# A change to a kernel

A Trainium2 kernel in raw Bass. Each change is traced through the code before it is run; then its result is given, and at the end why.

## The inputs

From the reference program:

~~~python
D_MODEL = 2048
BATCH = 1
SEQ = 256
DEPTH = 1
DEC_BATCH = 8
DEC_SEQ = 8
PAST_LEN = 1024
PAGE_SIZE = 128
N_HEADS = 16
HEAD_DIM = 64
KV_HEADS = 4
NSA_WIDTH = N_HEADS * HEAD_DIM
KV_WIDTH = KV_HEADS * HEAD_DIM
ROT_DIM = HEAD_DIM // 4
ROPE_THETA = 500000.0
L_CMP = 32
STRIDE = 16
CMP_R = L_CMP // STRIDE
CMP_HIDDEN = 128
L_SEL = 64
SEL_RATIO = L_SEL // STRIDE
SEL_INNER = (L_SEL - L_CMP) // STRIDE + 1
TOP_N = 16
WINDOW = 512
WIN_QB = 128
SEL_QB = 32
SGU_WIDTH = D_MODEL // 2
SGU_GROUPS = 8
SGU_GROUP_DIM = SGU_WIDTH // SGU_GROUPS
CHUNK = 128
MIX_WIDTH = NSA_WIDTH + SGU_WIDTH
IN_COLS = NSA_WIDTH + 6 * KV_WIDTH + 3 * N_HEADS + 2 * SGU_WIDTH
N_MEM = 256
MEM_HEADS = 4
MEM_HEAD_DIM = 128
MEM_WIDTH = MEM_HEADS * MEM_HEAD_DIM
N_GROUPS = 4
EXPERTS_PER_GROUP = 4
N_EXPERTS = N_GROUPS * EXPERTS_PER_GROUP
TOP_K_IN_GROUP = 2
EXPERT_FF = 512
EPS = 1e-6
NEG_INF = -1e30
BIG = 1e9
kernel_name = 'nsa_gmlp_hybrid_step'
~~~

The reference program's inputs, by name, type and shape:

~~~text
x_prompt: float32 [1, 256, 2048]
x_sample: float32 [8, 8, 2048]
cache_cmp_k: float32 [1, 80, 128, 4, 64]
cache_cmp_v: float32 [1, 80, 128, 4, 64]
cache_sel_k: float32 [1, 80, 128, 4, 64]
cache_sel_v: float32 [1, 80, 128, 4, 64]
cache_win_k: float32 [1, 8, 512, 4, 64]
cache_win_v: float32 [1, 8, 512, 4, 64]
cache_mem_k: float32 [1, 8, 256, 4, 128]
cache_mem_v: float32 [1, 8, 256, 4, 128]
page_table: int32 [8, 8]
mem_prompt: float32 [1, 256, 2048]
w_in: float32 [1, 2048, 4656]
g_attn_norm: float32 [1, 2048]
pe_cmp_k: float32 [1, 32, 64]
w_cmp_k1: float32 [1, 2048, 128]
w_cmp_k2: float32 [1, 128, 64]
pe_cmp_v: float32 [1, 32, 64]
w_cmp_v1: float32 [1, 2048, 128]
w_cmp_v2: float32 [1, 128, 64]
g_sgu_v: float32 [1, 1024]
w_sgu: float32 [1, 8, 128, 128]
b_sgu: float32 [1, 8, 128]
g_nsa_out: float32 [1, 1024]
g_sgu_out: float32 [1, 1024]
w_out: float32 [1, 2048, 2048]
g_mem_norm: float32 [1, 2048]
g_mem_src: float32 [1, 2048]
w_mem_q: float32 [1, 2048, 512]
w_mem_k: float32 [1, 2048, 512]
w_mem_v: float32 [1, 2048, 512]
w_mem_o: float32 [1, 512, 2048]
g_moe_norm: float32 [1, 2048]
w_router_group: float32 [1, 2048, 4]
w_router_expert: float32 [1, 2048, 16]
w_exp_gate: float32 [1, 16, 2048, 512]
w_exp_up: float32 [1, 16, 2048, 512]
w_exp_down: float32 [1, 16, 512, 2048]
g_final: float32 [2048]
~~~

## The kernel

This version passes the check below. Parts that the changes do not touch are left out, as marked.

~~~python
from contextlib import ExitStack, contextmanager
import concourse.bass as bass
import numpy as np
from concourse import mybir
F32 = mybir.dt.float32
I32 = mybir.dt.int32
ALU = mybir.AluOpType
ACT = mybir.ActivationFunctionType
AX = mybir.AxisListType.X
D = 2048
P = 128
KC = D // P
SEQ = 256
NB = 8
NT = 8
NS = NB * NT
# ... lines 17 to 19 left out
NH = 16
HD = 64
NG = 4
NJ = NH // NG
KVW = NG * HD
ROT = 16
STRIDE = 16
CH = 128
# ... lines 28 to 30 left out
NCP = NSUBP - 1
STRIDE_ROWS = PAGE // STRIDE
LSEL = 64
NBLK = PAST // LSEL
WIN = 512
SW = 1024
SG = 8
IN_COLS = 4656
NMEM = 256
MH = 4
MD = 128
MW = MH * MD
NE = 16
FF = 512
EPS = 1e-6
# ... lines 46 to 53 stand in the diff
    p = np.arange(P)
    rows = np.zeros((TILES, P))
    rows[0], rows[1] = p, P + p
    rows[2] = PAST + p % NT
    freqs = np.float32(500000.0) ** (-np.arange(ROT // 2, dtype=np.float32) / np.float32(ROT // 2))
    ang = rows.astype(np.float32)[:, :, None] * freqs[None, None, :].astype(np.float32)
# ... lines 60 to 85 left out
        "first": np.tile(4.0 - np.arange(4), (P, 1)),
        "tile_over": np.tile(np.array([-1.0, NS, 2 * NS, 3 * NS, 4 * NS]), (P, 1)),
        "before": np.tile((np.arange(NE)[None, :] < np.arange(NE)[:, None]).reshape(1, -1) * 1.0, (P, 1)),
# ... lines 89 to 105 left out
        self.sem, self.n, self.turn, self.eng = sem, 0, 0, None
    def on(self, eng):
        self.eng = eng
        return self
    def link(self, ins):
        self.n += 1
        ins.then_inc(self.sem, 1)
        self.eng.wait_ge(self.sem, self.turn + self.n)
    @contextmanager
    def loop(self, i, turns, per):
        start, self.turn = self.n, i * per
        yield
        assert self.n - start == per, self.n - start
        self.n, self.turn = start + turns * per, 0
def trunk(nc, A, out, scratch, const_at):
    top = ExitStack()
    with top:
        def sb(scope, name, shape, dt=F32):
            return scope.enter_context(nc.sbuf_tensor(name, shape, dt))
        kept_sems, phase_sems = [], []
        def sem(name, keep=False):
            handle = nc.alloc_semaphore(name=name)
            (kept_sems if keep else phase_sems).append(handle)
            return handle
# ... lines 130 to 133 left out
        bank2 = [top.enter_context(nc.psum_tensor(f"bank2_{i}", [P, 1024], F32)) for i in range(4)]
        bank = [bank2[i // 2][:, 512 * (i % 2):512 * (i % 2) + 512] for i in range(8)]
# ... lines 136 to 143 left out
        ident = cst("ident")
        gain_attn = sb(top, "gain_attn", [P, KC])
# ... lines 146 to 149 left out
        mem_kT = sb(top, "mem_kT", [P, MH, NMEM])
        mem_kv = sb(top, "mem_kv", [P, 2, 2 * MW])
        window_out = sem("window_out", True)
# ... lines 153 to 155 left out
            def _(sp):
                sp.dma_start(const[:, :], A["const"]).then_inc(const_loaded, 16)
                for dst, src in ((gain_attn, "g_attn_norm"), (gain_src, "g_mem_src"), (gain_mem, "g_mem_norm"),
                                 (gain_moe, "g_moe_norm")):
                    sp.dma_start(dst[:, :], A[src][0].rearrange("(p c) -> p c", c=KC)).then_inc(const_loaded, 16)
                sp.dma_start(gain_mix[0:64, :], A["g_nsa_out"][0].rearrange("(p c) -> p c", c=KC)).then_inc(const_loaded, 16)
                sp.dma_start(gain_mix[64:128, :], A["g_sgu_out"][0].rearrange("(p c) -> p c", c=KC)).then_inc(const_loaded, 16)
                sp.wait_ge(const_loaded, 16 * 7)
        cmp_rows = sb(top, "cmp_rows", [P, NB // 2], I32)
# ... lines 165 to 170 left out
                def _(sp):
                    sp.dma_start(pages_T[:, :], A["page_table"].rearrange("(i u) n -> (u n) i", u=2), allow_slow_non_contiguous=True).then_inc(pages_in, 16)
                @block.vector
                def _(dve):
                    dve.wait_ge(pages_in, 16)
                    dve.tensor_copy(pages_f[:, :], pages_T[:, :]).then_inc(pages_cast, 1)
                    dve.wait_ge(pages_spread, 1)
                    dve.tensor_scalar(cmp_rows[:, :], bank[7][:, 0:NB // 2], float(STRIDE_ROWS), cst("row_of"), ALU.mult, ALU.add).then_inc(rows_known, 1)
                @block.tensor
                def _(pe):
                    pe.wait_ge(pages_cast, 1)
                    pe.matmul(bank[7][:, 0:NB // 2], cst("page_of")[0:2 * NPG, :], pages_f[:, :], start=True, stop=True).then_inc(pages_spread, 1)
        def norm_transpose(tag, tiles, segs, stores=(), ahead=(), last=()):
# ... lines 184 to 187 left out
            with ExitStack() as scope:
# ... lines 189 to 193 left out
                def _(act):
                    for i, (src, _, _, loaded) in enumerate(tiles):
                        if loaded:
                            act.wait_ge(*loaded)
                        for j, (a, b) in enumerate(segs):
# ... lines 199 to 201 left out
                            act.activation(junk, src[:, a:b], ACT.Square,
                                           accum_out=ms[:, k:k + 1]).then_inc(squared, 1)
                    act.wait_ge(scaled, 1)
                    act.activation(ms[:, :], ms[:, :], ACT.Sqrt).then_inc(rooted, 1)
                @block.vector
                def _(dve):
                    own = dve_steps.on(dve)
                    dve.wait_ge(squared, n * ns)
                    dve.tensor_scalar(ms[:, :], ms[:, :], 1.0 / width, EPS, ALU.mult, ALU.add).then_inc(scaled, 1)
                    dve.wait_ge(rooted, 1)
                    own.link(dve.reciprocal(ms[:, :], ms[:, :]))
                    def normalise(i):
                        if i >= 2:
                            dve.wait_ge(turned, 4 * (i - 1))
                            if stores:
                                dve.wait_ge(stored[i % 2], 16 * (i // 2))
                        for j, (a, b) in enumerate(segs):
                            k = i * ns + j
# ... lines 220 to 230 stand in the diff
                            normalise(i)
                        if i >= 1:
                            drain(i - 1)
                @block.tensor
                def _(pe):
                    for i in range(n):
# ... lines 237 to 239 left out
                        for c in range(KC):
                            mm = pe.transpose(bank[(i % 2) * 4 + c // 4][:, (c % 4) * P:(c % 4) * P + P],
                                              hn[:, i % 2, c:D:KC], ident)
                            if c % 4 == 3:
                                mm.then_inc(turned, 1)
# ... lines 245 to 257 left out
        def transpose_jobs(tag, jobs, loads=(), after=None):
# ... lines 259 to 263 left out
                def _(sp):
                    for dst, src in loads:
                        sp.dma_start(dst, src).then_inc(loaded, 16)
# ... lines 267 to 288 left out
                def _(act):
                    copies(act, act.copy, 0)
                @block.vector
                def _(dve):
                    copies(dve, dve.tensor_copy, 1)
        def project(tag, hT, toks, plan, wbuf, residual=False, chunks=KC, aside=None, first=None, x_loaded=None):
# ... lines 295 to 305 left out
            with nc.Block() as block:
                @block.sync
                def _(sp):
                    def load(u, i, w, width, dst):
                        sp.wait_ge(ready[u], i * toks)
                        sp.dma_start(wbuf[u][:, 0:chunks, 0:width], w).then_inc(loaded[u], 16)
# ... lines 312 to 357 left out
                def _(dve):
                    if x_loaded:
                        dve.wait_ge(*x_loaded)
                    def take(u, i, w, width, dst):
                        for r in range(0, toks) if residual else range(1, toks, 2):
# ... lines 363 to 366 left out
                            if residual:
                                half = width // 2
# ... lines 369 to 374 left out
        with ExitStack() as scope:
            hmT = sb(scope, "hmT", [P, KC, NMEM])
            wbuf = [sb(scope, f"w_mem{u}", [P, KC, 512]) for u in range(2)]
            mem_w_loaded = sem("mem_w_loaded")
            with ExitStack() as inner:
                mem_x = sb(inner, "mem_x", [P, 2, D])
                mem_loaded = sem("mem_loaded")
                with nc.Block() as block:
                    @block.sync
                    def _(sp):
                        sp.dma_start(mem_x[:, :, :], A["mem_prompt"][0].rearrange("(r p) n -> p r n", p=P)).then_inc(mem_loaded, 16)
                norm_transpose("mem_src", [(mem_x[:, r, :], gain_src, hmT[:, :, r * P:(r + 1) * P], (mem_loaded, 16))
                                           for r in range(2)], [(0, D)], ahead=[(wbuf[0][:, :, :], w_view("w_mem_k"), mem_w_loaded)])
            project("mem_kv", hmT, 2, (0, None, [
# ... lines 389 to 400 stand in the diff
                with nc.Block() as block:
                    @block.sync
                    def _(sp):
                        sp.dma_start(x0[0:NS, 2, :], A["x_sample"].rearrange("b t n -> (b t) n")).then_inc(x_loaded, 16)
                        for r in range(2):
                            sp.dma_start(x0[:, r, :], A["x_prompt"][0, r * P:(r + 1) * P, :]).then_inc(x_loaded, 16)
                    @block.vector
                    def _(dve):
                        dve.memset(x0[NS:P, 2, :], 0.0)
# ... lines 410 to 496 stand in the diff
                    own.link(dve.reciprocal(vms[:, :], vms[:, :]))
                    dve.wait_ge(vgain_loaded, 16)
                    for r in range(TILES):
# ... lines 500 to 555 stand in the diff
        vc = sb(attn, "vc", [NCS, NB, KVW])
        vc_p = sb(attn, "vc_p", [NCP, KVW])
        pages = sb(attn, "pages", [1, NB * NPG], I32)
        with ExitStack() as scope:
            rawg = sb(scope, "rawg", [P, 2, STRIDE * KVW // 2])
            subT = sb(scope, "subT", [P, 8, 512])
            w1 = sb(scope, "w1", [P, 2, KC, CH])
            w2k = sb(scope, "w2k", [P, P])
            w2v = sb(scope, "w2v", [P, HD])
            pe_rows = sb(scope, "pe_rows", [KC, 2, P])
            peT = sb(scope, "peT", [P, 2, KC])
            pe_bias = sb(scope, "pe_bias", [P, 2])
            hid = sb(scope, "hid", [P, 504])
            cw_loaded, pe_turned, pe_copied, pe_summed, pe_ready, pages_loaded = (sem(x) for x in (
# ... lines 570 to 580 left out
            with nc.Block() as block:
                @block.sync
                def _(sp):
                    for u, kind in enumerate("kv"):
                        sp.dma_start(w1[:, u, :, :], A[f"w_cmp_{kind}1"][0].rearrange("(m p) h -> p m h", p=P)).then_inc(cw_loaded, 16)
                        sp.dma_start(pe_rows[:, u, :], A[f"pe_cmp_{kind}"][0].rearrange("(m l) d -> m (l d)", m=KC)).then_inc(cw_loaded, 16)
                    for n in range(2):
                        sp.dma_start(w2k[:, HD * n:HD * n + HD], A["w_cmp_k2"][0]).then_inc(cw_loaded, 16)
                    sp.dma_start(w2v[:, :], A["w_cmp_v2"][0]).then_inc(cw_loaded, 16)
                    sp.dma_start(pages[:, :], A["page_table"].rearrange("b n -> (b n)").unsqueeze(0)).then_inc(pages_loaded, 16)
                    for u in range(2):
                        src = out[("cmp_k_p", "cmp_v_p")[u]][0, 0].rearrange("(n s) g d -> n (s g d)", s=STRIDE)
                        for v in range(2):
                            sp.wait_ge(regrouped[v], NB + u - 1)
                        sp.dma_start(raw[0:NSUBP, u, :], src).then_inc(prompt_loaded[u], 16)
                    sp.wait_ge(pages_loaded, 16)
                @block.gpsimd
                def _(pool):
                    for turn in range(2, NB):
                        for v in range(2):
                            pool.wait_ge(regrouped[v], turn - 1)
# ... lines 602 to 618 stand in the diff
                            pe.wait_ge(regrouped[q // 4], turn + 1)
                        if turn * 4 + q // 2 > 1:
                            pe.wait_ge(sub_copied[q % 2], turn * 4 + q // 2 - 1)
                        for g in range(NG):
                            a = g * 512 + (q % 4) * P
                            mm = pe.transpose(bank[q % 4][:, g * n:g * n + n], rawg[0:n, q // 4, a:a + P], ident[0:n, 0:n])
                        mm.then_inc(sub_turned, 1)
                    def hidden(turn, q):
                        n, u = rows_of(turn), turn % 2
                        heads, nk = heads_of(turn)
# ... lines 629 to 632 left out
                        for r in range(2):
                            mm = pe.matmul(bank[4 + u][:, 0:heads * nk], w1[:, u, 8 * r + q, :], x[:, :, r:r + nk],
                                           start=(q == 0 and r == 0), stop=(q == 7 and r == 1))
                        if q == 7:
                            mm.then_inc(hid_summed, 1)
# ... lines 638 to 643 stand in the diff
                            mm = pe.matmul(bank[6][:, 0:heads * nk], w2k[:, :], hid[:, 0:heads * nk], start=True, stop=True)
                        else:
                            for k in range(heads):
                                mm = pe.matmul(bank[7][0:nk, HD * k:HD * k + HD], hid[:, nk * k:nk * k + nk], w2v[:, :],
                                               start=True, stop=True)
# ... lines 649 to 654 stand in the diff
                            if turn + 1 < TURNS:
                                turn_block(turn + 1, q)
# ... lines 657 to 659 left out
                def regroup(eng, copy, v, turn):
                    n, u = rows_of(turn), turn % 2
                    if turn < NB:
                        eng.wait_ge(raw_loaded[u], turn // 2 * 16 + 16)
                    else:
                        eng.wait_ge(prompt_loaded[u], 16)
                    if turn:
                        eng.wait_ge(sub_turned, (turn - 1) * 8 + 4 * v + 4)
                    half = raw[0:n, u, v * 2048:v * 2048 + 2048]
                    copy(rawg[0:n, v, :].rearrange("p (g s d) -> p g s d", g=NG, d=HD),
                         half.rearrange("p (s g d) -> p g s d", g=NG, d=HD)).then_inc(regrouped[v], 1)
# ... lines 671 to 675 left out
                def _(act):
                    regroup(act, act.copy, 0, 0)
                    for turn in range(TURNS + 1):
# ... lines 679 to 686 left out
                        if not turn:
                            act.wait_ge(pe_ready, 1)
                            continue
                        done = turn - 1
                        heads, nk = heads_of(done)
                        act.wait_ge(hid_summed, done + 1)
                        if done:
                            act.wait_ge(kv_made, done)
                        act.activation(hid[:, 0:heads * nk], bank[4 + done % 2][:, 0:heads * nk], ACT.Silu,
                                       bias=pe_bias[:, done % 2:done % 2 + 1]).then_inc(hid_ready, 1)
# ... lines 697 to 706 stand in the diff
                        dve.wait_ge(kv_made, turn + 1)
                        if turn % 2 == 0:
                            n = NCP if prompt else 2 * NCS
                            for h in range(2):
                                rows = slice(64 * h, 64 * h + 64)
                                src = bank[6][rows, 0:NG * n].rearrange("p (c g n) -> p c g n", c=2, g=2)[:, :, h, :]
                                dst = kcT_p[rows, :, :] if prompt else kcT[rows, :, i * n:i * n + n]
                                ins = dve.tensor_copy(dst, src)
                        elif prompt:
                            ins = dve.tensor_copy(vc_p[:, :], bank[7][0:NCP, 0:KVW])
                        else:
                            ins = dve.tensor_copy(vc[:, 2 * i:2 * i + 2, :].rearrange("p b (g d) -> p g b d", g=NG),
                                                  bank[7][0:NCS, :].rearrange("p (g b d) -> p g b d", g=NG, b=2))
                        ins.then_inc(kv_kept, 1)
                    for turn in range(TURNS):
                        for q in (1, 3):
                            copy_block(dve, dve.tensor_copy, turn, q)
                        if turn >= 2:
# ... lines 725 to 730 stand in the diff
                    keep(TURNS - 1)
        end_of_era()
        raw_scope.close()
        gates_ht = sb(attn, "gates_ht", [P, NB, 3])
        qr_bd = sb(attn, "qr_bd", [P, 2, NB, P])
# ... lines 736 to 749 left out
                def _(sp):
                    for h in range(NH):
                        sp.dma_start(gates_ht[h * NT:(h + 1) * NT, :, :],
                                     scratch["gates"][:, 3 * h:3 * h + 3].rearrange("(b t) c -> t b c", b=NB)).then_inc(gates_loaded, 16)
# ... lines 754 to 791 left out
                def _(act):
                    act.wait_ge(cmp_centred, 1)
                    act.activation(pc[:, :, :], sc[:, :, :], ACT.Exp).then_inc(cmp_exp, 1)
# ... lines 795 to 1026 left out
                def _(sp):
                    for b in range(NB):
                        sp.dma_start(scratch["moe_y"][b * NT:b * NT + NT, 0:SW].rearrange("t (h d) -> h t d", d=HD), o_s[:, b, :]).then_inc(o_stored, 16)
                    sp.wait_ge(o_stored, 16 * NB)
                    sp.dma_start(mix[0:NS, 2, 0:SW], scratch["moe_y"][0:NS, 0:SW]).then_inc(o_placed, 16)
                    sp.wait_ge(o_placed, 16)
# ... lines 1033 to 1101 left out
                def _(pool):
                    for n, (r, g, kind) in enumerate(STEPS):
                        if kind == 0:
                            c_mul = cst("cmp_mul", to="p (r k) -> p r k", r=2)[:, r, :].unsqueeze(1).to_broadcast([P, NJ, NCP])
                            pool.wait_ge(exp_c_ready, n // 2 + 1)
                            pool.tensor_tensor(s_c[:, :, :], s_c[:, :, :], c_mul, ALU.mult).then_inc(c_ready, 1)
# ... lines 1108 to 1173 left out
                def _(pool):
                    pool.memset(mix[NS:P, 2, :], 0.0)
# ... lines 1176 to 1216 left out
        wbuf = [sb(w_out_scope, f"w_out{u}", [P, KC, 512]) for u in range(2)]
        with nc.Block() as block:
            @block.sync
            def _(sp):
                sp.dma_start(x[0:NS, 2, :], A["x_sample"].rearrange("b t n -> (b t) n")).then_inc(x_again, 16)
                sp.dma_start(x[:, 0:2, :], A["x_prompt"][0].rearrange("(r p) n -> p r n", p=P)).then_inc(x_again, 16)
                sp.dma_start(wbuf[0][:, :, :], w_view("w_out")[:, :, 0:512]).then_inc(w_out_loaded, 16)
            @block.vector
            def _(dve):
                dve.memset(x[NS:P, 2, :], 0.0)
# ... lines 1227 to 1252 left out
                        def _(pe):
                            pe.wait_ge(wq_loaded, 16)
                            for h in range(MH):
                                for c in range(KC):
                                    mm = pe.matmul(bank[h][:, 0:TILES * P], w_q[:, c, h * MD:(h + 1) * MD], hT[:, c, :],
                                                   start=(c == 0), stop=(c == KC - 1))
                                mm.then_inc(hq_made, 1)
                        @block.vector
                        def _(dve):
                            for h in range(MH):
                                dve.wait_ge(hq_made, h + 1)
                                dve.tensor_copy(hqT[:, h, :], bank[h][:, 0:TILES * P])
# ... lines 1265 to 1332 left out
                    def _(act):
                        for n in range(4):
                            act.wait_ge(max_ready, n + 1)
                            for j in range(PARTS[n]):
                                act.activation(s[:, j, :], s[:, j, :], ACT.Exp, bias=stat[:, 0, j:j + 1],
                                               accum_out=stat[:, 1, j:j + 1]).then_inc(exp_ready, 1)
                            copy_blocks(act, act.copy, 0, n)
# ... lines 1340 to 1393 left out
        with ExitStack() as scope:
# ... lines 1395 to 1401 left out
            PAIRS = 2 * TILES
# ... lines 1403 to 1409 left out
            both = sb(scope, "both", [P, TILES, NE])
            wts = sb(scope, "wts", [P, TILES, 2])
            over = sb(scope, "over", [P, NE, 5])
            tiles = sb(scope, "tiles", [P, NE])
# ... lines 1414 to 1453 left out
                def _(act):
                    act.wait_ge(g_centred, 1)
                    act.activation(eg[:, :, :], eg[:, :, :], ACT.Exp).then_inc(g_exp, 1)
                    act.wait_ge(e_centred, 1)
                    act.activation(m[:, 5, :], m[:, 4, :], ACT.Exp).then_inc(e_exp, 1)
# ... lines 1459 to 1503 left out
                    L(dve.tensor_tensor(prior[:, :, :], cst("before", to="p (e f) -> p e f", e=NE),
                                        tiles[:, :].unsqueeze(1).to_broadcast([P, NE, NE]), ALU.mult))
# ... lines 1506 to 1717 left out
_SCRATCH = {"gates": (NS, 48), "hn": (SEQ + NS, D), "slots": ((3 * NE + 1) * P, 4), "moe_y": (2 * TILES * P, D)}
# ... lines 1719 to 1731 left out
    scratch = {n: nc.dram_tensor(f"scratch_{n}", shape, F32, kind="Internal").ap() for n, shape in _SCRATCH.items()}
# ... lines 1733 to 1735 left out
~~~

## The check

Each version is built for the chip and then run in the instruction-level simulator with its race detector on. The run must end, and the outputs must be finite and agree with the reference within bounds. A version can fail by a data race, a semaphore race, a deadlock, NaN or inf, wrong values, a read of memory that it has not written, or a refusal by the build. The simulator fills memory that was never written with NaN and refuses most reads of bytes that still belong to an earlier tile.

## Change 1, to the kernel above

~~~diff
--- before.py
+++ after.py
@@ -46,8 +46,11 @@
 NEG = -1e30
 SCALE = HD ** -0.5
 MSCALE = MD ** -0.5
-C_Q, C_KC, C_VC, C_KS, C_VS, C_KW, C_VW, C_G, C_U, C_V = 0, 1024, 1280, 1536, 1792, 2048, 2304, 2560, 2608, 3632
+Q_COLS = 1024
+Z_COLS = IN_COLS - Q_COLS
+C_KC, C_VC, C_KS, C_VS, C_KW, C_VW, C_G, C_U, C_V = 0, 256, 512, 768, 1024, 1280, 1536, 1584, 2608
 TILES = 3
+TOK = SEQ + NS
 TURNS_MAX = NE + 2 * (SEQ + NS) // NS
 BLANK = 1 << 20
 def shape_constants():
@@ -220,11 +223,12 @@
                             dve.tensor_scalar(hn[:, i % 2, a:b], tiles[i][0][:, a:b], ms[:, k:k + 1], None,
                                               ALU.mult).then_inc(normed, 1)
                     def drain(i):
+                        rows = tiles[i][2].shape[-1]
                         for j in range(4):
                             dve.wait_ge(turned, 4 * i + j + 1)
                             dve.tensor_tensor(tiles[i][2][:, 4 * j:4 * j + 4, :],
-                                              bank[(i % 2) * 4 + j].rearrange("p (c r) -> p c r", c=4),
-                                              tiles[i][1][:, 4 * j:4 * j + 4].unsqueeze(2).to_broadcast([P, 4, P]),
+                                              bank[(i % 2) * 4 + j].rearrange("p (c r) -> p c r", c=4)[:, :, 0:rows],
+                                              tiles[i][1][:, 4 * j:4 * j + 4].unsqueeze(2).to_broadcast([P, 4, rows]),
                                               ALU.mult).then_inc(drained, 1)
                     for i in range(n + 1):
                         if i < n:
@@ -389,12 +393,23 @@
                 (w_view("w_mem_k"), 512, lambda r: mem_kv[:, r, 0:512]),
                 (w_view("w_mem_v"), 512, lambda r: mem_kv[:, r, 512:1024])]), wbuf, first=mem_w_loaded)
         attn = top.enter_context(ExitStack())
-        Z = sb(attn, "Z", [P, TILES, IN_COLS])
+        raw_scope = top.enter_context(ExitStack())
+        raw = raw_scope.enter_context(nc.sbuf_tensor("raw", [P, 2, STRIDE * KVW], F32, side="right"))
+        raw_loaded = [sem(f"raw_loaded{u}", True) for u in range(2)]
+        def gather_cmp(pool, turn):
+            u, i = turn % 2, turn // 2
+            pool.indirect_dma_start(out=raw[:, u, :], out_offset=None,
+                                    in_=A[("cache_cmp_k", "cache_cmp_v")[u]][0].rearrange("p (n s) g d -> (p n) (s g d)", s=STRIDE),
+                                    in_offset=bass.IndirectOffsetOnAxis(ap=cmp_rows[:, i:i + 1], axis=0)).then_inc(raw_loaded[u], 16)
+        Z = sb(attn, "Z", [P, TILES, Z_COLS])
+        qT = sb(attn, "qT", [P, 8, TOK])
+        qrT = sb(attn, "qrT", [P, 8, TOK])
+        kT = sb(attn, "kT", [P, 4, TOK])
         with ExitStack() as scope:
-            hT = sb(scope, "hT", [P, KC, TILES * P])
-            wbuf = [sb(scope, "w_in0", [P, KC, 512])]
+            hT = sb(scope, "hT", [P, KC, TOK])
             w_in = w_view("w_in")
             w_in_loaded = sem("w_in_loaded")
+            first_w = raw[:, :, :].rearrange("p u (c n) -> p (u c) n", n=512)
             with ExitStack() as inner:
                 x0 = sb(inner, "x0", [P, TILES, D])
                 x_loaded = sem("x_loaded")
@@ -410,87 +425,222 @@
                     @block.gpsimd
                     def _(pool):
                         pool.memset(Z[NS:P, 2, :], 0.0)
-                norm_transpose("attn", [(x0[:, r, :], gain_attn, hT[:, :, r * P:(r + 1) * P], (x_loaded, 48))
+                norm_transpose("attn", [(x0[:, r, :], gain_attn, hT[:, :, r * P:min(r * P + P, TOK)], (x_loaded, 48))
                                         for r in range(TILES)], [(0, D)],
-                               ahead=[(wbuf[0][:, :, :], w_in[:, :, 0:512], w_in_loaded)])
-            wbuf.append(sb(scope, "w_in1", [P, KC, 512]))
-            def shift_windows(act):
-                for cache, dst in (("cache_win_k", "win_k_s"), ("cache_win_v", "win_v_s")):
-                    act.dma_start(out[dst][0, :, 0:WIN - NT].rearrange("b (s t) g d -> b s (t g d)", s=NT),
-                                  A[cache][0, :, NT:WIN].rearrange("b (s t) g d -> b s (t g d)", s=NT)).then_inc(window_out, 16)
-            project("w_in", hT, TILES, (4, lambda i, u: (w_in[:, :, bass.ds(i * 1024 + u * 512, 512)], 512,
-                                                       lambda r: Z[:, r, bass.ds(i * 1024 + u * 512, 512)]), [
-                (w_in[:, :, 4096:4608], 512, lambda r: Z[:, r, 4096:4608]),
-                (w_in[:, :, 4608:IN_COLS], 48, lambda r: Z[:, r, 4608:IN_COLS])]), wbuf, aside=shift_windows, first=w_in_loaded)
-        qT = sb(attn, "qT", [P, 8, TILES * P])
-        qrT = sb(attn, "qrT", [P, 8, TILES * P])
-        kT = sb(attn, "kT", [P, 4, TILES * P])
-        state_out = sem("state_out")
-        raw_scope = top.enter_context(ExitStack())
-        raw = raw_scope.enter_context(nc.sbuf_tensor("raw", [P, 2, STRIDE * KVW], F32, side="right"))
-        raw_loaded = [sem(f"raw_loaded{u}", True) for u in range(2)]
-        def gather_cmp(pool, turn):
-            u, i = turn % 2, turn // 2
-            pool.indirect_dma_start(out=raw[:, u, :], out_offset=None,
-                                    in_=A[("cache_cmp_k", "cache_cmp_v")[u]][0].rearrange("p (n s) g d -> (p n) (s g d)", s=STRIDE),
-                                    in_offset=bass.IndirectOffsetOnAxis(ap=cmp_rows[:, i:i + 1], axis=0)).then_inc(raw_loaded[u], 16)
-        with ExitStack() as scope:
-            QQ = sb(scope, "QQ", [P, TILES, 1024])
-            QR = sb(scope, "QR", [P, TILES, 1024])
+                               ahead=[(first_w, w_in[:, :, 0:512], w_in_loaded)])
+            wbuf = [first_w, sb(scope, "w_in1", [P, KC, 512])]
+            QQ = sb(scope, "QQ", [P, TILES, 512])
+            QR = sb(scope, "QR", [P, TILES, 512])
             vgain = sb(scope, "vgain", [P, SW])
-            with ExitStack() as inner:
-                ta = sb(inner, "rope_a", [P, 256])
-                tb = sb(inner, "rope_b", [P, 256])
-                vjunk = sb(inner, "vjunk", [P, SW])
-                vms = sb(inner, "vms", [P, TILES])
-                q_copied, v_squared, v_scaled, v_rooted = (sem(x) for x in ("q_copied", "v_squared", "v_scaled", "v_rooted"))
-                roped, gated, v_ready, vgain_loaded = (sem(x) for x in ("roped", "gated", "v_ready", "vgain_loaded"))
-                block = inner.enter_context(nc.Block())
+            ta = sb(scope, "rope_a", [P, 128])
+            tb = sb(scope, "rope_b", [P, 128])
+            vjunk = sb(scope, "vjunk", [P, SW])
+            vms = sb(scope, "vms", [P, TILES])
+            loaded = [w_in_loaded, sem("w_in_loaded1")]
+            ready = [sem(f"w_in_ready{u}") for u in range(2)]
+            taken_a, taken_d, roped, turned, v_squared, v_scaled, v_rooted, v_ready, gated, vgain_loaded, state_out = (sem("w_in_" + x) for x in (
+                "taken_a", "taken_d", "roped", "turned", "v_squared", "v_scaled", "v_rooted", "v_ready", "gated", "vgain_loaded", "state_out"))
+            copied = [sem(f"w_in_copied{v}") for v in range(2)]
+            GUV = [C_G, C_G + 420, C_G + 840, C_G + 1260, C_G + 1680, Z_COLS]
+            Q0, KS, Q1, KW, KC_, V2, V1, UV, U1, GU = range(10)
+            COLS = {Q0: (0, 512), Q1: (512, 512), KS: (Q_COLS + C_KS, 512), KW: (Q_COLS + C_KW, 512), KC_: (Q_COLS + C_KC, 512)}
+            for n in range(5):
+                COLS[V2 + n] = (Q_COLS + GUV[4 - n], GUV[5 - n] - GUV[4 - n])
+            NT_IN = len(COLS)
+            def tok_rows(r):
+                return P if r < 2 else NS
+            def q_jobs(c):
+                return [([(j, src[0:tok_rows(r), r, P * j:P * j + P]) for j in range(NJ)], tok_rows(r), dst[:, 4 * c:4 * c + 4, r * P:r * P + tok_rows(r)])
+                        for r in range(TILES) for src, dst in ((QQ, qT), (QR, qrT))]
+            k_jobs = [([(n, Z[0:tok_rows(r), r, col:col + P]) for n, col in enumerate((C_KS, C_KS + P, C_KW, C_KW + P))], tok_rows(r),
+                       kT[:, :, r * P:r * P + tok_rows(r)]) for r in range(TILES)]
+            m_jobs = [([(h, mem_kv[:, r, h * MD:(h + 1) * MD]) for h in range(MH)], P, mem_kT[:, :, r * P:(r + 1) * P]) for r in range(2)]
+            JOBS = {KS: m_jobs + q_jobs(0), KW: q_jobs(1), KC_: k_jobs}
+            J_BEFORE = {n: sum(len(JOBS.get(m, ())) for m in range(n)) for n in range(NT_IN + 1)}
+            def copy_jobs(eng, copy, v, n):
+                for k, (_, rows, dst) in enumerate(JOBS.get(n, ()), J_BEFORE[n]):
+                    if k % 2 == v:
+                        eng.wait_ge(turned, k + 1)
+                        copy(dst, bank[3 + 4 * v][:, :].rearrange("p (c r) -> p c r", c=4)[:, :, 0:rows]).then_inc(copied[v], 1)
+            with nc.Block() as block:
+                @block.sync
+                def _(sp):
+                    stored = [0]
+                    def store(dst, src):
+                        stored[0] += 1
+                        sp.dma_start(dst, src).then_inc(state_out, 16)
+                    def state(kind, col):
+                        for r in range(2):
+                            store(out[kind + "_p"][0, 0, r * P:(r + 1) * P].rearrange("r g d -> r (g d)"),
+                                  Z[:, r, col:col + KVW])
+                    def state_s(kind, col):
+                        store(out[kind + "_s"][0].rearrange("b t g d -> (b t) (g d)"),
+                              Z[0:NS, 2, col:col + KVW])
+                    def window(kind, col):
+                        state(kind, col)
+                        for b in range(NB):
+                            store(out[kind + "_s"][0, b, WIN - NT:WIN].rearrange("t g d -> t (g d)"),
+                                  Z[b * NT:(b + 1) * NT, 2, col:col + KVW])
+                    def load(n):
+                        a, width = COLS[n]
+                        if n >= 2:
+                            sp.wait_ge(ready[n % 2], TILES * (n // 2))
+                        sp.dma_start(wbuf[n % 2][:, :, 0:width], w_in[:, :, a:a + width]).then_inc(loaded[n % 2], 16)
+                    load(1)
+                    sp.dma_start(vgain[:, :], A["g_sgu_v"][0].partition_broadcast(P)).then_inc(vgain_loaded, 16)
+                    for n, kind in enumerate(("mem_k_p", "mem_v_p")):
+                        for r in range(2):
+                            store(out[kind][0, 0, r * P:(r + 1) * P].rearrange("r h d -> r (h d)"),
+                                  mem_kv[:, r, n * MW:(n + 1) * MW])
+                    for n in range(2, NT_IN):
+                        load(n)
+                        done = n - 2
+                        if done in (KS, KW, KC_):
+                            sp.wait_ge(taken_a, done + 1)
+                            sp.wait_ge(taken_d, done + 1)
+                            if done != KC_:
+                                sp.wait_ge(roped, done + 1)
+                        if done == KS:
+                            for kind, col in (("sel_k", C_KS), ("sel_v", C_VS)):
+                                state(kind, col)
+                                state_s(kind, col)
+                        if done == KW:
+                            window("win_k", C_KW)
+                            window("win_v", C_VW)
+                        if done == KC_:
+                            for kind, col in (("cmp_k", C_KC), ("cmp_v", C_VC)):
+                                state(kind, col)
+                                state_s(kind, col)
+                    sp.wait_ge(v_ready, TILES)
+                    store(out["sgu_v_s"][0].rearrange("b t n -> (b t) n"), Z[0:NS, 2, C_V:C_V + SW])
+                    sp.wait_ge(gated, 1)
+                    store(scratch["gates"], Z[0:NS, 2, C_G:C_G + 48])
+                    sp.wait_ge(state_out, 16 * stored[0])
                 @block.gpsimd
                 def _(pool):
+                    pool.wait_ge(ready[0], TILES * (NT_IN // 2))
                     for turn in range(2):
                         gather_cmp(pool, turn)
+                @block.tensor
+                def _(pe):
+                    def multiply(n):
+                        u, width = n % 2, COLS[n][1]
+                        half = width // 2
+                        pe.wait_ge(loaded[u], n // 2 * 16 + 16)
+                        if n >= 2:
+                            pe.wait_ge(taken_a, n - 1)
+                            if n - 2 <= KC_:
+                                pe.wait_ge(taken_d, n - 1)
+                        for r in range(TILES):
+                            for c in range(KC):
+                                w = wbuf[u][:, c, 0:width]
+                                if n in (Q0, Q1):
+                                    w = w.rearrange("p (g j d) -> p j g d", g=2, j=NJ)
+                                if r < 2:
+                                    mm = pe.matmul(bank[4 * u + r][:, 0:width], hT[:, c, r * P:(r + 1) * P], w, start=(c == 0), stop=(c == KC - 1))
+                                    continue
+                                for h in range(2):
+                                    part = w[:, 2 * h:2 * h + 2] if n in (Q0, Q1) else w[:, h * half:(h + 1) * half]
+                                    mm = pe.matmul(bank[4 * u + r][64 * h:64 * h + 64, 0:half], hT[:, c, r * P:r * P + NS], part,
+                                                   start=(c == 0), stop=(c == KC - 1))
+                            mm.then_inc(ready[u], 1)
+                    def turn_blocks(n):
+                        for k, (blocks, rows, _) in enumerate(JOBS.get(n, ()), J_BEFORE[n]):
+                            if k == J_BEFORE[n] + (len(m_jobs) if n == KS else 0):
+                                pe.wait_ge(taken_a, n)
+                                pe.wait_ge(roped, n)
+                            if k >= 2:
+                                pe.wait_ge(copied[k % 2], k // 2)
+                            for j, src in blocks:
+                                mm = pe.transpose(bank[3 + 4 * (k % 2)][:, j * P:j * P + rows], src, ident[0:rows, 0:rows])
+                            mm.then_inc(turned, 1)
+                    for n in range(NT_IN):
+                        multiply(n)
+                        turn_blocks(n)
                 @block.scalar
                 def _(act):
                     own = act_steps.on(act)
-                    for r in range(TILES):
-                        for c in range(2):
-                            a = C_Q + 512 * c
-                            for dst in (QR, QQ):
-                                act.copy(dst[:, r, 512 * c:512 * c + 512].rearrange("p (j g d) -> p g j d", j=NJ, g=2),
-                                         Z[:, r, a:a + 512].rearrange("p (g j d) -> p g j d", j=NJ, g=2)).then_inc(q_copied, 1)
-                    own.link(act.activation(Z[:, :, C_U:IN_COLS], Z[:, :, C_U:IN_COLS], ACT.Gelu_apprx_tanh))
-                    for r in range(TILES):
-                        if r:
-                            act.wait_ge(v_squared, r)
-                        act.activation(vjunk[:, :], Z[:, r, C_V:C_V + SW], ACT.Square,
-                                       accum_out=vms[:, r:r + 1]).then_inc(v_squared, 1)
+                    act.wait_ge(ready[0], 1)
+                    for cache, dst in (("cache_win_k", "win_k_s"), ("cache_win_v", "win_v_s")):
+                        act.dma_start(out[dst][0, :, 0:WIN - NT].rearrange("b (s t) g d -> b s (t g d)", s=NT),
+                                      A[cache][0, :, NT:WIN].rearrange("b (s t) g d -> b s (t g d)", s=NT)).then_inc(window_out, 16)
+                    def take(n):
+                        u, (a, width) = n % 2, COLS[n]
+                        z, half = a - Q_COLS, width // 2
+                        for r in (0, 2) if n in (KS, KW, KC_) else range(TILES):
+                            act.wait_ge(ready[u], TILES * (n // 2) + r + 1)
+                            src = bank[4 * u + r]
+                            if n == Q1 and r == 0:
+                                act.wait_ge(turned, J_BEFORE[KS + 1])
+                            if n in (Q0, Q1):
+                                dst = QQ[:, r, :]
+                            else:
+                                dst = Z[:, r, z:z + width]
+                            pieces = [(dst, src[:, 0:width])] if r < 2 else [(dst[0:NS, 0:half], src[0:NS, 0:half]), (dst[0:NS, half:width], src[NS:P, 0:half])]
+                            for to, of in pieces:
+                                ins = act.activation(to, of, ACT.Gelu_apprx_tanh) if n > KC_ and n != GU else act.copy(to, of)
+                        ins.then_inc(taken_a, 1)
+                    for n in range(NT_IN):
+                        take(n)
+                        if n == UV:
+                            act.wait_ge(taken_a, n + 1)
+                            for r in range(TILES):
+                                if r:
+                                    act.wait_ge(v_squared, r)
+                                act.activation(vjunk[:, :], Z[:, r, C_V:C_V + SW], ACT.Square,
+                                               accum_out=vms[:, r:r + 1]).then_inc(v_squared, 1)
+                            act.wait_ge(v_scaled, 1)
+                            act.activation(vms[:, :], vms[:, :], ACT.Sqrt).then_inc(v_rooted, 1)
+                        copy_jobs(act, act.copy, 0, n)
+                    act.wait_ge(taken_a, NT_IN)
+                    act.activation(Z[:, :, C_U:GUV[1]], Z[:, :, C_U:GUV[1]], ACT.Gelu_apprx_tanh)
                     act.activation(Z[:, :, C_G:C_G + 48], Z[:, :, C_G:C_G + 48], ACT.Sigmoid).then_inc(gated, 1)
-                    act.wait_ge(v_scaled, 1)
-                    act.activation(vms[:, :], vms[:, :], ACT.Sqrt).then_inc(v_rooted, 1)
                 @block.vector
                 def _(dve):
                     own = dve_steps.on(dve)
                     cos2 = cst("cos2", to="p (r n) -> p r n", r=TILES)
                     sin2 = cst("sin2", to="p (r n) -> p r n", r=TILES)
-                    def rope(x, r, n, like):
-                        def over(v):
-                            while len(v.shape) < len(x.shape):
-                                v = v.unsqueeze(1)
-                            return v.to_broadcast(list(x.shape[:-1]) + [v.shape[-1]])
-                        a, b = like(ta[:, 0:n * ROT]), like(tb[:, 0:n * ROT])
-                        dve.tensor_tensor(a, x, over(cos2[:, r, :]), ALU.mult)
-                        ix = tuple([slice(None)] * (len(x.shape) - 1))
-                        dve.tensor_tensor(b[ix + (slice(0, 8),)], x[ix + (slice(8, 16),)], over(sin2[:, r, 0:8]), ALU.mult)
-                        own.link(dve.tensor_tensor(b[ix + (slice(8, 16),)], x[ix + (slice(0, 8),)], over(sin2[:, r, 8:16]), ALU.mult))
+                    def rope(x, r, heads):
+                        a, b = (t[:, 0:heads * ROT].rearrange("p (h d) -> p h d", d=ROT) for t in (ta, tb))
+                        over = lambda v, k: v.unsqueeze(1).to_broadcast([P, heads, k])
+                        dve.tensor_tensor(a, x, over(cos2[:, r, :], ROT), ALU.mult)
+                        dve.tensor_tensor(b[:, :, 0:8], x[:, :, 8:16], over(sin2[:, r, 0:8], 8), ALU.mult)
+                        own.link(dve.tensor_tensor(b[:, :, 8:16], x[:, :, 0:8], over(sin2[:, r, 8:16], 8), ALU.mult))
                         own.link(dve.tensor_tensor(x, a, b, ALU.add))
-                    dve.wait_ge(q_copied, 4 * TILES)
-                    for r in range(TILES):
-                        rope(QR[:, r, :].rearrange("p (h d) -> p h d", d=HD)[:, :, 0:ROT], r, NH,
-                             lambda v: v.rearrange("p (h d) -> p h d", d=ROT))
-                        rope(Z[:, r, C_KS:C_KS + 1024].rearrange("p (k h d) -> p k h d", k=2, d=HD)[:, :, 0:NG, 0:ROT], r, 2 * NG,
-                             lambda v: v.rearrange("p (k h d) -> p k h d", k=2, d=ROT))
-                    dve.sem_inc(roped, 1)
+                    def take(n):
+                        u, (a, width) = n % 2, COLS[n]
+                        z = a - Q_COLS
+                        if n in (Q0, Q1):
+                            if n == Q1:
+                                dve.wait_ge(turned, J_BEFORE[KS + 1])
+                            else:
+                                dve.memset(QR[NS:P, 2, :], 0.0)
+                            for r in range(TILES):
+                                dve.wait_ge(ready[u], TILES * (n // 2) + r + 1)
+                                src = bank[4 * u + r]
+                                if r < 2:
+                                    ins = dve.tensor_copy(QR[:, r, :], src)
+                                else:
+                                    dve.tensor_copy(QR[0:NS, r, 0:256], src[0:NS, 0:256])
+                                    ins = dve.tensor_copy(QR[0:NS, r, 256:512], src[NS:P, 0:256])
+                            ins.then_inc(taken_d, 1)
+                            dve.wait_ge(taken_d, n + 1)
+                            for r in range(TILES):
+                                rope(QR[:, r, :].rearrange("p (h d) -> p h d", d=HD)[:, :, 0:ROT], r, 2 * NJ)
+                        else:
+                            dve.wait_ge(ready[u], TILES * (n // 2) + 2)
+                            dve.tensor_copy(Z[:, 1, z:z + width], bank[4 * u + 1][:, 0:width]).then_inc(taken_d, 1)
+                            if n == KC_:
+                                return
+                            dve.wait_ge(taken_d, n + 1)
+                            dve.wait_ge(taken_a, n + 1)
+                            for r in range(TILES):
+                                rope(Z[:, r, z:z + KVW].rearrange("p (h d) -> p h d", d=HD)[:, :, 0:ROT], r, NG)
+                        dve.sem_inc(roped, 1)
+                    for n in range(NT_IN):
+                        if n <= KC_:
+                            take(n)
+                        copy_jobs(dve, dve.tensor_copy, 1, n)
                     dve.wait_ge(v_squared, TILES)
                     dve.tensor_scalar(vms[:, :], vms[:, :], 1.0 / SW, EPS, ALU.mult, ALU.add).then_inc(v_scaled, 1)
                     dve.wait_ge(v_rooted, 1)
@@ -500,56 +650,8 @@
                         v = Z[:, r, C_V:C_V + SW]
                         dve.scalar_tensor_tensor(out=v, in0=v, scalar=vms[:, r:r + 1], in1=vgain[:, :],
                                                  op0=ALU.mult, op1=ALU.mult).then_inc(v_ready, 1)
-                @block.sync
-                def _(sp):
-                    stored = [0]
-                    def store(dst, src):
-                        stored[0] += 1
-                        sp.dma_start(dst, src).then_inc(state_out, 16)
-                    sp.dma_start(vgain[:, :], A["g_sgu_v"][0].partition_broadcast(P)).then_inc(vgain_loaded, 16)
-                    def state(kind, col):
-                        for r in range(2):
-                            store(out[kind + "_p"][0, 0, r * P:(r + 1) * P].rearrange("r g d -> r (g d)"),
-                                         Z[:, r, col:col + KVW])
-                    def state_s(kind, col):
-                        store(out[kind + "_s"][0].rearrange("b t g d -> (b t) (g d)"),
-                                     Z[0:NS, 2, col:col + KVW])
-                    for kind, col in (("cmp_k", C_KC), ("cmp_v", C_VC), ("sel_v", C_VS)):
-                        state(kind, col)
-                        state_s(kind, col)
-                    state("win_v", C_VW)
-                    for n, kind in enumerate(("mem_k_p", "mem_v_p")):
-                        for r in range(2):
-                            store(out[kind][0, 0, r * P:(r + 1) * P].rearrange("r h d -> r (h d)"),
-                                         mem_kv[:, r, n * MW:(n + 1) * MW])
-                    sp.wait_ge(roped, 1)
-                    state("sel_k", C_KS)
-                    state_s("sel_k", C_KS)
-                    state("win_k", C_KW)
-                    for kind, col in (("win_k_s", C_KW), ("win_v_s", C_VW)):
-                        for b in range(NB):
-                            store(out[kind][0, b, WIN - NT:WIN].rearrange("t g d -> t (g d)"),
-                                         Z[b * NT:(b + 1) * NT, 2, col:col + KVW])
-                    sp.wait_ge(gated, 1)
-                    store(scratch["gates"], Z[0:NS, 2, C_G:C_G + 48])
-                    sp.wait_ge(v_ready, TILES)
-                    store(out["sgu_v_s"][0].rearrange("b t n -> (b t) n"), Z[0:NS, 2, C_V:C_V + SW])
-                    sp.wait_ge(state_out, 16 * stored[0])
             def bank_view(n):
                 return lambda b: b[:, 0:n * P].rearrange("p (c r) -> p c r", c=n)
-            jobs = []
-            for r in range(TILES):
-                rows = slice(r * P, (r + 1) * P)
-                for src, dst in ((QQ, qT), (QR, qrT)):
-                    for c in range(2):
-                        jobs.append(([(P, P, j * P, src[:, r, (4 * c + j) * P:(4 * c + j + 1) * P]) for j in range(NJ)],
-                                     [(dst[:, 4 * c:4 * c + 4, rows], bank_view(4))]))
-                jobs.append(([(P, P, n * P, Z[:, r, col:col + P]) for n, col in enumerate((C_KS, C_KS + P, C_KW, C_KW + P))],
-                             [(kT[:, :, rows], bank_view(4))]))
-            for r in range(2):
-                jobs.append(([(P, P, h * P, mem_kv[:, r, h * MD:(h + 1) * MD]) for h in range(MH)],
-                             [(mem_kT[:, :, r * P:(r + 1) * P], bank_view(4))]))
-            transpose_jobs("qk", jobs)
         end_of_era()
         kcT = sb(attn, "kcT", [P, 2, NB * NCS])
         kcT_p = sb(attn, "kcT_p", [P, 2, NCP])
@@ -602,17 +704,6 @@
                         gather_cmp(pool, turn)
                 @block.tensor
                 def _(pe):
-                    pe.wait_ge(cw_loaded, 16 * 7)
-                    for u in range(2):
-                        mm = pe.transpose(bank[0][:, 16 * u:16 * u + KC], pe_rows[:, u, :], ident[0:KC, 0:KC])
-                    mm.then_inc(pe_turned, 1)
-                    pe.wait_ge(pe_copied, 1)
-                    for u in range(2):
-                        for m in range(KC):
-                            mm = pe.matmul(bank[1][:, u:u + 1], w1[:, u, m, :], peT[:, u, m:m + 1],
-                                           start=(m == 0), stop=(m == KC - 1))
-                    mm.then_inc(pe_summed, 1)
-                    pe.wait_ge(pe_ready, 1)
                     def turn_block(turn, q):
                         n = rows_of(turn)
                         if q % 4 == 0:
@@ -638,6 +729,8 @@
                     def keys_values(turn):
                         heads, nk = heads_of(turn)
                         pe.wait_ge(hid_ready, turn + 1)
+                        if turn == 0:
+                            pe.wait_ge(pe_ready, 1)
                         if turn >= 2:
                             pe.wait_ge(kv_kept, turn - 1)
                         if turn % 2 == 0:
@@ -649,6 +742,16 @@
                         mm.then_inc(kv_made, 1)
                     for q in range(8):
                         turn_block(0, q)
+                    pe.wait_ge(cw_loaded, 16 * 7)
+                    for u in range(2):
+                        mm = pe.transpose(bank[7][:, 16 * u:16 * u + KC], pe_rows[:, u, :], ident[0:KC, 0:KC])
+                    mm.then_inc(pe_turned, 1)
+                    pe.wait_ge(pe_copied, 1)
+                    for u in range(2):
+                        for m in range(KC):
+                            mm = pe.matmul(bank[6][:, u:u + 1], w1[:, u, m, :], peT[:, u, m:m + 1],
+                                           start=(m == 0), stop=(m == KC - 1))
+                    mm.then_inc(pe_summed, 1)
                     for turn in range(TURNS):
                         for q in range(8):
                             hidden(turn, q)
@@ -697,10 +800,11 @@
                 @block.vector
                 def _(dve):
                     regroup(dve, dve.tensor_copy, 1, 0)
-                    dve.wait_ge(pe_turned, 1)
-                    dve.tensor_copy(peT[:, :, :], bank[0][:, 0:32].rearrange("p (u m) -> p u m", u=2)).then_inc(pe_copied, 1)
-                    dve.wait_ge(pe_summed, 1)
-                    dve.tensor_copy(pe_bias[:, :], bank[1][:, 0:2]).then_inc(pe_ready, 1)
+                    def bias():
+                        dve.wait_ge(pe_turned, 1)
+                        dve.tensor_copy(peT[:, :, :], bank[7][:, 0:32].rearrange("p (u m) -> p u m", u=2)).then_inc(pe_copied, 1)
+                        dve.wait_ge(pe_summed, 1)
+                        dve.tensor_copy(pe_bias[:, :], bank[6][:, 0:2]).then_inc(pe_ready, 1)
                     def keep(turn):
                         i = turn // 2
                         prompt = turn >= NB
@@ -725,6 +829,8 @@
                             keep(turn - 2)
                         for q in (5, 7):
                             copy_block(dve, dve.tensor_copy, turn, q)
+                        if turn == 0:
+                            bias()
                         if turn + 1 < TURNS:
                             regroup(dve, dve.tensor_copy, 1, turn + 1)
                     keep(TURNS - 2)
~~~

### Trace

1. Hunks in order.
- Constants: Z loses the 1024 q columns; `TOK` = 320.
- `drain`: slices to `rows`.
- `raw` is allocated earlier; Z, qT, qrT, kT shrink; `first_w` aliases `raw`.
- The w_in projection, rope, transposes and stores fuse into one block: 10 column tiles, banks 0-2 and 4-6 for products, banks 3 and 7 for transposes; semaphores ready, taken_a, taken_d, roped, turned, copied.
- cmp phase: the pe_bias work moves after `turn_block(0, q)`, onto banks 7 and 6; `bias()` on DVE; `pe_ready` wait moves into `keys_values(0)`.

2. Column plan. GUV = 1536, 1956, 2376, 2796, 3216, 3632. V2 = Z 3216..3632 (416), V1 2796..3216, UV 2376..2796, U1 1956..2376, GU 1536..1956. V occupies 2608..3632, so it is complete after UV (n=7), where the Square runs behind `act.wait_ge(taken_a, n + 1)`. GU is copied raw, then Gelu covers 1584..1956 and Sigmoid 1536..1584 behind `taken_a` 10. Widths fit a bank, and coverage is complete.

3. PSUM readers for Q0 (n=0, u=0). PE ends each row tile with `mm.then_inc(ready[u], 1)`. ACT's `take` loops `range(TILES)` because Q0 is not in (KS, KW, KC_). At r=0 it runs `act.wait_ge(ready[0], 1)` and then `act.copy(QQ[:, 0, :], bank[0][:, 0:512])`. DVE's `take(0)` at r=0 runs `dve.wait_ge(ready[0], 1)` and then `dve.tensor_copy(QR[:, r, :], src)` with `src = bank[0]`. Both are released by the same increment and read bank 0 on all 128 partitions. Does anything order them? ACT waits only on ready (and turned for Q1). DVE waits only on ready and turned. Neither waits on the other's `taken`. The Trainium skill, "PSUM — Partial Sum Buffer", states that any two of TensorE, ScalarE and VectorE on one bank and quadrant at once raise `PSUM_COLLISION`, reads against reads included. The same holds at r=1 (bank 1), r=2 (bank 2: ACT reads `src[0:NS]` and `src[NS:P]`, as DVE does), and for Q1 (n=2). The passing code copied q out of Z in SBUF, and in `project` DVE took only `range(1, toks, 2)`. For KS, KW and KC_ the new code keeps the split: ACT takes r 0 and 2, DVE takes r 1. For Q0 and Q1 two engines share a bank with no order between them. This is a bank conflict.

4. Bank reuse by multiply. n≥2 waits `taken_a` ≥ n-1 and, for n-2 ≤ 4, `taken_d` ≥ n-1. At n=2 the value is 1, which covers Q0's copies. At n=6, `taken_d` is 5 (KC_). At n=9, `taken_a` is 8 (n=7 taken). The increment sits on the last copy of a strict FIFO queue. Closed by these waits.

5. wbuf reload. `load(n)` waits `ready[n % 2]` ≥ 3·(n//2): n=2 gives 3, n=9 gives 12. PE waits `loaded` ≥ 16·(n//2)+16, with one DMA in flight per slot. The gather into `raw` waits `ready[0]` ≥ 15, which follows n=8, the last reader of wbuf[0]. Safe.

6. Transposes. JOBS: KS has 2+6 = 8, KW 6, KC_ 3. J_BEFORE is 0, 0, 8, 8, 14, 17 for n=0..5.
- n=1, k=2: waits `taken_a` 1 and `roped` 1 (Q0 roped).
- n=3, k=8: waits `taken_a` 3 and `roped` 3 (Q1).
- n=4, k=14: waits `roped` 4 (KW roped).
- Bank reuse: k=2 waits `copied[0]` ≥ 1, and k=16 waits `copied[0]` ≥ 8.
- QQ/QR overwrite at Q1 waits `turned` ≥ 8.

Even jobs go to ACT on bank 3 and odd jobs to DVE on bank 7, so these banks have a single reader.

7. Deadlock in the fused block? DVE: take(1) needs `taken_a` 2, and ACT's take(1) needs ready[1] 3 only. PE does multiply(1), then turn_blocks(1), which needs copied[1]. DVE gives that after take(1), which does not depend on later PE work. multiply(2) needs taken 1. For n=3, turn_blocks needs roped 3, from DVE's take(2), which needs turned 8 and ready[0] 6, both already given. DVE's take(3) needs `taken_a` 4; ACT's take(3) comes before its copy_jobs(3). No cycle forms.

8. Stores. For done=KS (1) the waits are `taken_a`, `taken_d` and `roped` at 2; for KW (3) at 4. `roped` counts n=0..3, so it reaches 4. `dve.sem_inc(roped, 1)` follows `own.link`, which waits for the last add to complete. KC_ waits taken 5 only. `gated` sits on the Sigmoid, issued after the Gelu on ACT's FIFO. All closed.

9. Unwritten bytes. Rope on `QR[:, 2, :]` reads rows 64..127, which `dve.memset(QR[NS:P, 2, :], 0.0)` writes. The memset carries no increment, but `dve.wait_ge(taken_d, 1)` waits on a later DVE instruction before rope reads. QQ rows 64.. of tile 2 are never read, since jobs take `0:tok_rows(r)`. Z rows 64.. of tile 2 come from the pool memset in an earlier block. qT, qrT and kT columns 256..320 are written; whether later readers go past 320 lies in lines left out.

10. Operands. The r=2 matmuls write `bank[..][64*h:64*h+64, 0:half]`. The two groups sit in one bank but in different quadrants (0-63 and 64-127), which the Trainium skill, "PSUM — Partial Sum Buffer", calls independent for `first_mm`. The `p j g d` moving view keeps dim 0 as the partition. The halves j 0-1 and j 2-3 land in QQ columns 0:256 and 256:512, which matches (j g d). The partition-shifting copies `src[NS:P]` to rows 0..63 start on quadrant boundaries; the Trainium skill does not say more on them.

11. cmp phase. The `cw_loaded` wait still precedes `hidden(0, q)`, which reads w1. PE's turn_block(0, q) needs `sub_copied` from the copy_blocks. The pe transposes follow, then `pe_copied` comes from `bias()`, which runs after copy_block (0,7). The copy_block body is left out. Banks 6 and 7 are rewritten by keys_values: turn 0 waits `pe_ready` (bank 6 read done), and bank 7's read precedes it through `pe_copied`. ACT reads pe_bias after `pe_ready`. In ACT's turn 0 that wait comes after its copies, by the printed order. No fault in the printed lines.

12. Weighing. The counts of steps 4 to 8 agree and no cycle appears. The one fault found is step 3: ACT and DVE read banks 0, 1 and 2 on the same quadrants, released by the same `ready[0]` values, with no wait between them. It is present on every schedule and arises at the first tile, n=0, before any other new code. A residual chance remains that the race detector lets read against read pass, or that the build refuses a new matmul operand. The forecast is a PSUM bank conflict between ScalarE and VectorE.

Verdict before the run: it fails with a data race (chance of passing: 30 in 100).

### Result

The version failed with a data race.

~~~text
PsumBankConflict: PSUM bank conflict (core 0): Activation READ(bank2_0) and the earlier DVE READ(bank2_0) both use PSUM bank 0, partitions 0-31, and nothing orders them: the earlier instruction is DVE instruction #36 and engine Activation is only synchronized with DVE instructions through #34.
Prior Instruction I-1389 : DVE TensorCopy wait:S[w_in_ready0]>=1 out=[dt.float32@QR_set:[[1536, 128], [1, 512]]] in=[dt.float32@bank2_0_set:[[1024, 128], [1, 512]]] 
Current Instruction I-1292 : ACT TensorCopy wait:S[w_in_ready0]>=1 out=[dt.float32@QQ_set:[[1536, 128], [1, 512]]] in=[dt.float32@bank2_0_set:[[1024, 128], [1, 512]]] 
~~~

## Trying a fix

Step 3 found this fault. The message pairs DVE's Q0 copy from `bank2_0` into `QR` with ACT's copy from it into `QQ`, both waiting on `w_in_ready0` >= 1. An ACT wait on `taken_d` before its q copies supplies the order, for Q0 and Q1 alike, and leaves DVE's path to rope as written.

~~~diff
--- before.py
+++ after.py
@@ -568,4 +568,6 @@
                         u, (a, width) = n % 2, COLS[n]
                         z, half = a - Q_COLS, width // 2
+                        if n in (Q0, Q1):
+                            act.wait_ge(taken_d, n + 1)
                         for r in (0, 2) if n in (KS, KW, KC_) else range(TILES):
                             act.wait_ge(ready[u], TILES * (n // 2) + r + 1)
~~~

`taken_d` reaches 1 after DVE's three Q0 tiles and 3 after Q1, so ACT reads each bank only once DVE has left it. DVE's Q1 copies need `turned` 8, whose ACT share comes from `copy_jobs` of KS, ahead of ACT's Q1 wait, so no cycle forms. The other tiles already split banks by engine. What remains is a later fault hidden by this one, in the cmp phase or in lines left out that read the shortened qT, qrT and kT. Chance of passing: 82 in 100.

The patched version passed the check.

The pass confirms that ordering ACT's q copies behind DVE's removes the conflict, and that the added wait closes no cycle; the patched version was not run on a chip. The patch cures the fault with somewhat more order than needed: `taken_d` rises once per column tile, so ACT also gives up reading one bank while DVE reads another. Q0 and Q1 are both mended; neither half was run alone.

## Why change 1 failed

The rule comes from the message and from the Trainium skill, "PSUM — Partial Sum Buffer": two engines may not use one bank and quadrant at once, even if both only read. Before the change ACT copied q out of `Z` in SBUF, where this rule does not apply.

A chip would be harmed too: by that page, overlapping reads raise `PSUM_COLLISION` (status 1004) and mostly return wrong data; not run on a chip.

The trace in hindsight. Step 3 decided it. Step 12 is false in "before any other new code": the sliced `drain`, the load into `first_w` and `multiply(0)` all run earlier. Step 11 is also false in "by the printed order": ACT's copies of turn 0 are not among the printed lines.

The failing run settles that the detector refuses read against read, and, since it reached the simulator, that the build accepts the new r=2 matmuls. The patched version keeps the `QR` memset of step 9 and passes, so the detector accepts its order. Step 9's later readers and, in step 11, `copy_block` and the place of ACT's copies rested on left-out lines; the pass showed no fault in either.

To carry over. When a change lets ScalarE and VectorE both evacuate matmul results, list the bank and partitions each one reads per tile. Accesses by two engines to one bank and quadrant, reads included, need an order between them, and a release that both share gives none. Add that order, or remove the shared access, for example by letting one engine copy from SBUF.
